# A change to a kernel

A Trainium2 kernel in raw Bass. Each change is traced through the code before it is run; then its result is given, and at the end why.

## The inputs

From the reference program:

~~~python
D_MODEL = 1024
BATCH = 1
SEQ = 512
DEPTH = 2
HEAD_DIM = 64
ROPE_THETA = 10000.0
NORM_EPS = 1e-6
BLOCK = 128
A_HEADS = 6
IDX_HEADS = 8
IDX_DIM = 64
TOPK_MAX = 256
B_GROUPS = ((128, 1), (512, 4), (2048, 16))
B_HEADS_PER_GROUP = 4
B_HEADS = B_HEADS_PER_GROUP * len(B_GROUPS)
C_HEADS = 8
C_KV_HEADS = 2
C_WINDOW = 128
N_BRANCHES = 3
D_FF = 4 * D_MODEL
IN_WIDTHS = (A_HEADS * HEAD_DIM, HEAD_DIM, HEAD_DIM,
             IDX_HEADS * IDX_DIM, IDX_DIM, IDX_HEADS,
             B_HEADS * HEAD_DIM, B_HEADS * HEAD_DIM, B_HEADS * HEAD_DIM,
             C_HEADS * HEAD_DIM, C_KV_HEADS * HEAD_DIM, C_KV_HEADS * HEAD_DIM,
             N_BRANCHES * D_MODEL)
IN_WIDTH = sum(IN_WIDTHS)
SB_HEADS = 4
MLA_HEADS = 4
RWKV_HEADS = 8
SB_WIDTH = SB_HEADS * HEAD_DIM
MLA_WIDTH = MLA_HEADS * HEAD_DIM
RWKV_WIDTH = RWKV_HEADS * HEAD_DIM
MIX_WIDTH = SB_WIDTH + MLA_WIDTH + RWKV_WIDTH
MLA_Q_LORA = 192
MLA_KV_LORA = 128
MLA_NOPE_DIM = 64
MLA_ROPE_DIM = 32
def setup_inputs(seed=0):
    out = dict(first_inputs(seed))
    for name, value in second_inputs(seed + 1).items():
        if name != "x":
            out[name + "_2"] = value
    return out
def setup_inputs(seed=0):
    import zlib
    import numpy as np
    out = dict(_drawn_inputs(seed))
    spreads = {}
    factors = {'idx_k_norm': 3.262,
     'sinks': 8.0,
     'mla_q_norm_2': 8.0,
     'mla_kv_norm_2': 8.0,
     'rwkv_w2_2': 3.809,
     'rwkv_a0_2': 6.695,
     'rwkv_gn_g_2': 8.0,
     'rwkv_gn_b_2': 8.0,
     'ffn_conv_b_2': 8.0}
    for name, (base, spread) in spreads.items():
        noise = np.random.default_rng([zlib.crc32(name.encode()), seed]).standard_normal(out[name].shape)
        drawn = base * np.exp(spread * noise) if base else spread * noise
        out[name] = __import__('jax').numpy.asarray(drawn.astype(out[name].dtype))
    for name, factor in factors.items():
        out[name] = (out[name] * factor).astype(out[name].dtype)
    return out
~~~

## The kernel

This version passes the check below. Parts that the changes do not touch are left out, as marked.

~~~python
from contextlib import ExitStack
import numpy as np
import concourse.bass as bass
from concourse import mybir
F32 = mybir.dt.float32
F32R = mybir.dt.float32r
I32 = mybir.dt.int32
ALU = mybir.AluOpType
ACT = mybir.ActivationFunctionType
AX_X = mybir.AxisListType.X
P = 128
L = 512
# ... lines 13 to 16 left out
HD = 64
A_HEADS, IDX_HEADS, B_GROUP_HEADS, C_HEADS = 6, 8, 4, 8
# ... lines 19 to 21 left out
NEG = -1.0e30
# ... lines 23 to 47 left out
QW = NOPE + RD
PAIRS, CH = 4, 64
NCH = L // CH
# ... lines 51 to 64 left out
(C2_CAUSAL, C2_SBKEEP, C2_SBNEG, C2_TRI, C2_RW, C2_ND, C2_NO, C2_NDT, C2_I4, C2_RESET, C2_COS, C2_SIN) = (
    514, 1026, 1154, 1282, 1410, 1922, 2050, 2178, 2690, 3202, 3714, 4226)
# ... lines 67 to 70 left out
    def up(self, instruction, by=1):
        instruction.then_inc(self.sem, by)
        self.n += by
        return self.sem, self.base + self.n
class Banks:
    def __init__(self, start=0):
        self.fills, self.at, self.next = [start] * 8, {}, 0
    def plan(self, name):
        b = self.next
        self.next = (b + 1) % 8
        self.fills[b] += 1
        self.at[name] = (b, self.fills[b], 0)
    def plan_body(self, names, times):
        at = []
        before = list(self.fills)
# ... lines 86 to 94 left out
def build(nc, d, debug=False, stop=None):
    ctx = ExitStack()
    with ctx:
# ... lines 98 to 109 left out
        cst = place("cst", 4096, 4800)
# ... lines 111 to 113 left out
        ps = ctx.enter_context(nc.psum_tensor("ps", [P, 8, L], F32))
        full = [sem(f"bank{b}_full") for b in range(8)]
        read = [sem(f"bank{b}_read") for b in range(8)]
# ... lines 117 to 122 left out
        S = {n: sem(n) for n in (
            "rope_arg", "rope_sin", "squared", "root", "normed", "swapped", "roped", "ik_squared", "ik_normed",
            "relued", "iscored", "mask_ready", "row_min", "exped", "den_ready", "scaled", "sink_exped", "pt_kept", "o_kept",
            "gate_kept", "gated", "merged_ready", "h_ready", "hidden_kept", "slab_used",
# ... lines 127 to 133 stand in the diff
            nc.gpsimd.sem_clear(range(nums[0], nums[-1] + 1))
            nc.all_engine_barrier()
        ident = cst[:, C1_ID:C1_ID + P]
        ones = cst[:, C1_ONE:C1_ONE + P]
        blk = cst[:, C1_BLK:C1_BLK + P]
        causal = cst[:, C1_CAUSAL:C1_CAUSAL + P]
# ... lines 140 to 152 left out
        def weight_room(tag, at, raws, width=2048):
# ... lines 154 to 157 left out
        with nc.Block() as block:
            @block.sync
            def _(sy):
                for c in range(DC):
                    sy.dma_start(h[:, c, :], d["x"][c]).then_inc(loaded, 16)
                sy.dma_start(cst[:, 0:N_C1], d["cst1"]).then_inc(loaded, 16)
                sy.dma_start(swp[:, 0, :].bitcast(I32), d["pos"]).then_inc(loaded, 16)
            @block.vector
            def _(dve):
# ... lines 167 to 176 left out
                for dst, quarter in ((sin, 0.0), (cos, 0.25)):
# ... lines 178 to 192 left out
                    nc.vector.tensor_scalar(dst, dst, -3.1415925, None, ALU.max).then_inc(S["rope_arg"], 1)
                dve.wait_ge(S["rope_sin"], 2)
                nc.vector.tensor_scalar(sin, sin, cst[:, C1_SIGN:C1_SIGN + 1], None, ALU.mult).then_inc(dve_own, 1)
            @block.scalar
            def _(act):
                for n, dst in enumerate((sin, cos)):
                    act.wait_ge(S["rope_arg"], n + 1)
                    nc.scalar.activation(dst, dst, ACT.Sin).then_inc(S["rope_sin"], 1)
        close_block()
        def bank_to_fill(pe, jobs, name, it=None):
            b, n, per = jobs.at[name]
            if per:
                pe.wait_ge(read[b], it * per + (n - 1))
            elif n > 1:
                pe.wait_ge(read[b], n - 1)
            return b
        def bank_filled(eng, jobs, name, it=None):
            b, n, per = jobs.at[name]
            eng.wait_ge(full[b], it * per + n if per else n)
            return b
        def read_of(jobs, name, it=None):
            b, n, per = jobs.at[name]
            return read[b], (it * per + n if per else n)
# ... lines 216 to 231 left out
        def norm_apply(dve, jobs, name, gain, own, roots, r, x, dst=None):
            b = bank_filled(dve, jobs, name)
            nc.vector.tensor_scalar(r, ps[:, b, :], 1.0 / D, 1e-6, ALU.mult, ALU.add).then_inc(read[b], 1)
# ... lines 235 to 242 left out
        def split_u_hi(act, x):
            for c in range(DC):
                act.wait_ge(S["normed"], c + 1)
                nc.scalar.activation(u_hi[:, c, :], x[:, c % 4, :], ACT.Copy).then_inc(S["u_hi"], 1)
# ... lines 247 to 251 left out
        def split_w_hi(act, W, k, count, width=2048):
            raw, hi, lo = W
            nc.scalar.activation(hi[:, k % 2, 0:width], raw[:, k % raw.shape[1], 0:width], ACT.Copy).then_inc(S["w_hi"], 1)
        def split_w_lo(dve, W, k, count, width=2048):
            raw, hi, lo = W
            dve.wait_ge(S["w_hi"], count)
            nc.vector.tensor_tensor(lo[:, k % 2, 0:width], raw[:, k % raw.shape[1], 0:width],
                                    hi[:, k % 2, 0:width].bitcast(F32), ALU.subtract).then_inc(S["w_lo"], 1)
# ... lines 260 to 263 left out
        def dense_tile(pe, jobs, name, W, k, half, first_wait=None, it=None, x=None, first=0):
# ... lines 265 to 268 left out
            for c in range(DC):
                if first_wait is not None:
                    pe.wait_ge(first_wait, c + 1 + first)
# ... lines 272 to 274 left out
        with nc.Fori(0, DEPTH) as layer:
# ... lines 276 to 296 left out
            with nc.Block() as block:
# ... lines 298 to 331 left out
                def _(act, jobs=jobs):
# ... lines 333 to 337 left out
                    def swap(i, src):
# ... lines 339 to 342 left out
                        for q in range(4):
                            o = q ^ 1
                            nc.scalar.activation(swp[32 * q:32 * q + 32, i % 2, :], src[32 * o:32 * o + 32, :],
                                                 ACT.Copy).then_inc(S["swapped"], 1)
# ... lines 347 to 359 left out
                    for s in range(N_V1):
                        for tb in range(TB):
# ... lines 362 to 365 left out
                            else:
                                nc.scalar.activation(av[:, tb, :], ps[:, b, 0:HD], ACT.Copy)
                                nc.scalar.activation(cv[:, tb, :], ps[:, b, HD:3 * HD], ACT.Copy)
                                nc.scalar.activation(iw[:, tb, :], ps[:, b, 3 * HD:3 * HD + IDX_HEADS], ACT.Copy,
                                                     scale=IDX_HEADS ** -0.5).then_inc(read[b], 1)
# ... lines 371 to 441 left out
            with nc.Block() as block:
# ... lines 443 to 508 left out
                def _(act, jobs=jobs):
                    i = 0
                    for b in range(1, TB):
                        for hd in range(IDX_HEADS):
# ... lines 513 to 515 left out
                            nc.scalar.activation(rel[:, i % 2, 0:(b + 1) * P], ps[:, bank, 0:(b + 1) * P], ACT.Relu,
                                                 scale=HD ** -0.5).then_inc(read[bank], 1)
# ... lines 518 to 557 left out
                def _(dve, jobs=jobs):
# ... lines 559 to 594 left out
                    for s0, s1, s2, s3, s4 in steps():
                        if s0 is not None:
# ... lines 597 to 614 left out
                            first = mn if br == "A" else part[:, 0:1]
                            t = nc.vector.tensor_tensor_reduce(out=sc[:, k % 4, 0:w0], in0=ps[:, bank, 0:w0], in1=mask,
                                                               scale=-(HD ** -0.5), scalar=-NEG, op0=ALU.add, op1=ALU.min,
# ... lines 618 to 806 left out
                            dense_tile(pe, jobs, ("up", t), WF, t // 2, t % 2, it=hf)
# ... lines 808 to 883 left out
        jobs = Banks()
# ... lines 885 to 903 left out
        rr, rk, rv = (rw_in[:, PAIRS * i:PAIRS * (i + 1), :] for i in range(3))
# ... lines 905 to 925 left out
        with nc.Fori(0, DEPTH) as layer:
# ... lines 927 to 931 left out
            with nc.Block() as block:
# ... lines 933 to 963 left out
                def _(act, jobs=jobs):
# ... lines 965 to 976 left out
                    for t in range(N_T2):
                        b = bank_filled(act, jobs, ("t", t))
                        if t < T2_RW:
                            dst = [sbqk[:, 0, :], sbqk[:, 1, :], sbqk[:, 2, :], sbqk[:, 3, :], cq[:, 0, :], cq[:, 1, :],
# ... lines 981 to 1046 left out
            with nc.Block() as block:
                @block.tensor
                def _(pe, jobs=jobs):
# ... lines 1050 to 1072 left out
                    for m, s in steps2():
# ... lines 1074 to 1079 left out
                        if s[1] is not None:
# ... lines 1081 to 1083 left out
                            for c in range(TB):
                                b = bank_to_fill(pe, jobs, ("later", hd, c))
                                for c2 in range(c, TB):
                                    i = nc.tensor.matmul(ps[:, b, (c2 - c) * P:L - c * P],
                                                         cst[:, C2_TRI:C2_TRI + P] if c2 == c else ones,
                                                         x[:, ZO[c2]:ZO[c2 + 1]], start=(c2 == c), stop=(c2 == TB - 1),
                                                         skip_group_check=True)
                                i.then_inc(full[b], 1)
                        if s[2] is not None:
# ... lines 1093 to 1095 left out
                            for c in range(TB):
                                i = nc.tensor.matmul(ps[half(hd), b, c * P:L], sbv[:, c, hd * HD:(hd + 1) * HD],
                                                     zs[hd % 2][:, ZO[c]:ZO[c + 1]], start=(c == 0), stop=(c == TB - 1),
                                                     skip_group_check=True)
# ... lines 1100 to 1132 left out
                def _(act, jobs=jobs):
# ... lines 1134 to 1139 left out
                    for hd in range(MLA_HEADS):
                        b = bank_filled(act, jobs, ("q", hd))
                        nc.scalar.activation(mq[0:QW, hd, :], ps[0:QW, b, :], ACT.Copy).then_inc(read[b], 1)
                        b = bank_filled(act, jobs, ("k", hd))
                        nc.scalar.activation(mk[0:HD, hd, :], ps[0:HD, b, :], ACT.Copy).then_inc(read[b], 1)
                    for tb in range(TB):
                        b = bank_filled(act, jobs, ("mv", tb))
                        nc.scalar.activation(mv[:, tb, :], ps[:, b, 0:256], ACT.Copy).then_inc(read[b], 1)
                    own = Signal(act_own)
                    for m, s in steps2():
                        if s[0] is not None:
# ... lines 1151 to 1155 left out
                            act.wait_ge(*own.up(nc.scalar.activation(x, x, ACT.Exp, scale=-1.0)))
# ... lines 1157 to 1166 left out
                        if m[1] is not None:
# ... lines 1168 to 1170 left out
                            nc.scalar.activation(sc2[:, k % 4, 0:w], sc2[:, k % 4, 0:w], ACT.Exp, bias=small[:, k % 4:k % 4 + 1],
                                                 scale=-1.0, accum_out=small[:, 4 + k % 4:5 + k % 4]).then_inc(S["exped"], 1)
                        if m[2] is not None:
# ... lines 1174 to 1179 left out
                            nc.scalar.activation(pt2[:, k % 2, 0:w], ps[:, b, 0:w], ACT.Copy).then_inc(read[b], 1)
                        if m[3] is not None:
# ... lines 1182 to 1184 left out
                            nc.scalar.activation(o2_hi[half(hd), 2 + hd // 2, tb * P:(tb + 1) * P], ps[half(hd), b, 0:P],
                                                 ACT.Copy).then_inc(S["o_kept"], 1)
# ... lines 1187 to 1213 left out
                def _(dve, jobs=jobs):
# ... lines 1215 to 1218 left out
                    for i, (name, n) in enumerate((("cq_sum", Q_LORA), ("ckv_sum", P))):
                        b = bank_filled(dve, jobs, name)
                        nc.vector.tensor_scalar(mrs[:, i, :], ps[:, b, :], 1.0 / n, 1e-6, ALU.mult, ALU.add).then_inc(read[b], 1)
# ... lines 1222 to 1230 left out
                    nc.vector.tensor_tensor(kr, kr, krs[64:96, :], ALU.add).then_inc(S["kr_ready"], 1)
                    for hd in range(MLA_HEADS):
                        b = bank_filled(dve, jobs, ("qs", hd))
                        tmp = msq[64:96, hd % 2, :]
# ... lines 1235 to 1238 left out
                        nc.vector.tensor_tensor(tmp, ps[64:96, b, :], sn, ALU.mult).then_inc(read[b], 1)
# ... lines 1240 to 1243 left out
                        nc.vector.tensor_tensor(x, x, tmp, ALU.add).then_inc(S["q_ready"], 1)
                    for m, s in steps2():
# ... lines 1246 to 1254 left out
                        if m[0] is not None:
# ... lines 1256 to 1261 left out
                            nc.vector.tensor_tensor_reduce(out=sc2[:, k % 4, 0:w], in0=ps[:, b, 0:w],
                                                           in1=cst[:, C2_CAUSAL + L - w:C2_CAUSAL + L],
                                                           scale=-(QW ** -0.5), scalar=-NEG, op0=ALU.add, op1=ALU.min,
# ... lines 1265 to 1270 left out
                        if s[1] is not None:
                            hd = s[1]
                            for c in range(TB):
                                b = bank_filled(dve, jobs, ("later", hd, c))
                                x = zs[hd % 2][:, ZO[c]:ZO[c + 1]]
                                nc.vector.tensor_tensor(x, x, ps[:, b, 0:L - c * P], ALU.subtract).then_inc(read[b], 1)
# ... lines 1277 to 1281 left out
                        if s[2] is not None:
# ... lines 1283 to 1286 left out
                            nc.vector.tensor_tensor(o2_lo[half(hd), hd // 2, :], ps[half(hd), b, :],
                                                    o2_hi[half(hd), hd // 2, :].bitcast(F32), ALU.subtract).then_inc(read[b], 1)
                        if m[3] is not None:
# ... lines 1290 to 1294 left out
                            x = (half(hd), 2 + hd // 2, slice(tb * P, (tb + 1) * P))
                            nc.vector.tensor_tensor(o2_lo[x], ps[half(hd), b, 0:P], o2_hi[x].bitcast(F32), ALU.subtract)\
                              .then_inc(read[b], 1)
            close_block()
            alpha, beta = place("alpha", 17352, PAIRS, L)[:, :, :], place("beta", 19400, PAIRS, L)[:, :, :]
# ... lines 1300 to 1302 left out
            both = lambda name, at0, at1, *shape: [place(f"{name}{i}", at, *shape) for i, at in enumerate((at0, at1))]
            xs = both("xs", IN2, 21448, PAIRS, 2 * P)
            x3 = both("x3", IN2 + 1024, 22472, 3, PAIRS * P)
            xt = both("xt", IN2 + 2560, 24008, PAIRS, 3 * P)
            m4 = both("m4", 25544, 27592, PAIRS, 4 * P)
            inv = [place(f"inv{i}", 29640 + 512 * i, L)[:, :] for i in range(2)]
            state, rbuf, xbuf = (place(n, 30664 + 512 * i, L)[:, :] for i, n in enumerate(("state", "rbuf", "xbuf")))
# ... lines 1310 to 1318 stand in the diff
            SOLVE = [
                [("p2", "ndt", "nd", "act"), ("p2t", "nd", "ndt", "dve")],
                [("ip4", "p2t", "p2", "plus"), ("wt", "ip2", "q1", "act")],
                [("et", "ip4", "wt", "dve"), ("e", "wt", "ip4", "act")],
                [("m", "et", "no", "act"), ("mt", "no", "et", "dve")],
                [("m2", "mt", "m", "act"), ("m2t", "m", "mt", "dve")],
                [("im4", "m2t", "m2", "plus"), ("f1", "im2", "q2", "act")],
                [("ft", "im4", "f1", "act")],
# ... lines 1327 to 1333 stand in the diff
                    jobs.plan((name, p))
# ... lines 1335 to 1359 stand in the diff
                    pe.wait_ge(*read_of(jobs, (x, c)))
            def chain_pe(pe, jobs, c, what):
                q = c % 2
                b = bank_to_fill(pe, jobs, (what, c))
                if what == "r":
                    pe.wait_ge(S["state_ready"], c + 1)
                    pe.wait_ge(*read_of(jobs, ("first", c, PAIRS - 1)))
                    pe.wait_ge(*read_of(jobs, ("second", c, PAIRS - 1)))
                    pe.wait_ge(S["solved"], PAIRS * (c + 1))
                if what == "x":
                    pe.wait_ge(*read_of(jobs, ("inv", c)))
# ... lines 1371 to 1373 left out
                for p in range(PAIRS):
                    out = ps[:, b, p * P:(p + 1) * P]
                    bt, kt, vt = (xt[q][:, p, i * P:(i + 1) * P] for i in range(3))
                    al, rho = xs[q][:, p, 0:P], xs[q][:, p, P:2 * P]
                    mb, gt, mk2 = (m4[q][:, p, i * P:(i + 1) * P] for i in (1, 2, 3))
                    pairs = {"r": [(al, pr(state, p)), (gt, vt)],
                             "x": [(pr(inv[q], p), pr(rbuf, p))],
                             "t": [(bt, pr(xbuf, p)), (kt, vt)],
                             "y": [(pr(state, p), rho), (pr(xbuf, p), mb), (vt, mk2)]}[what]
                    for i, (lhs, rhs) in enumerate(pairs):
                        m = nc.tensor.matmul(out, lhs, rhs, start=(p == 0 and i == 0),
# ... lines 1385 to 1398 stand in the diff
                    sy.dma_start(lora, d["w2"][bass.ds(layer, 1), S2_LORA, :, 0:1024].rearrange("a p c -> p (a c)"))\
                      .then_inc(loaded, 16)
                    sy.wait_ge(loaded, 16)
                @block.tensor
                def _(pe, jobs=jobs):
                    pe.wait_ge(loaded, 16)
                    pe.wait_ge(S["lora_in"], 1)
                    for name, rows, src in (("w", slice(0, 64), wdad), ("a", slice(64, 128), wdad)):
                        for p in range(PAIRS):
                            b = bank_to_fill(pe, jobs, (name, p))
                            nc.tensor.matmul(ps[:, b, :], lora[rows, p * P:(p + 1) * P], src[rows, :], start=True, stop=True)\
                              .then_inc(full[b], 1)
                    for name, src, sig in (("kk", w4t, "kk_sq"), ("bonus", bonus, "first_masked")):
                        for p in range(PAIRS):
# ... lines 1413 to 1434 stand in the diff
                                    for x in (lhs, rhs):
# ... lines 1436 to 1446 stand in the diff
                            if sig is None:
                                pe.wait_ge(*read_of(jobs, ("y", NCH - 1)))
                            else:
                                pe.wait_ge(S[sig], p + 1)
                            nc.tensor.matmul(ps[:, b, :], blk, src[:, p, :], start=True, stop=True).then_inc(full[b], 1)
                    for p in range(PAIRS):
                        b = bank_to_fill(pe, jobs, ("g", p))
# ... lines 1454 to 1456 left out
                def _(act, jobs=jobs):
# ... lines 1458 to 1465 left out
                    for p in range(PAIRS):
                        nc.scalar.activation(w4t[:, p, :], rk[:, p, :], ACT.Square, scale=prm_col(P2_KK + p))\
# ... lines 1468 to 1471 left out
                    act.wait_ge(S["decayed"], PAIRS)
                    act.wait_ge(S["decayed"], PAIRS + 1)
                    nc.scalar.activation(w2t, w3t, ACT.Exp).then_inc(S["chunk_in"], 1)
# ... lines 1475 to 1492 stand in the diff
                                    b = bank_filled(act, jobs, (what, c - 1))
                                    nc.scalar.activation(rbuf if what == "r" else xbuf, ps[:, b, :], ACT.Copy,
# ... lines 1495 to 1504 stand in the diff
                    for p in range(PAIRS):
                        act.wait_ge(*read_of(jobs, ("var", p)))
                        nc.scalar.activation(w3t[:, p, :], w3t[:, p, :], ACT.Sqrt).then_inc(S["root"], 1)
                    for p in range(PAIRS):
                        act.wait_ge(*read_of(jobs, ("g", p)))
                        nc.scalar.activation(o2_hi[:, 4 + p, :], w1t[:, p, :], ACT.Copy).then_inc(S["o_kept"], 1)
                @block.gpsimd
                def _(pool, jobs=jobs):
# ... lines 1513 to 1540 stand in the diff
                    chain = lambda i: dve.wait_ge(*own.up(i))
                    for p in range(PAIRS):
                        b = bank_filled(dve, jobs, ("kk", p))
                        nc.vector.tensor_scalar(w6t[:, p, :], ps[:, b, :], 1e-12, None, ALU.max).then_inc(read[b], 1)
# ... lines 1545 to 1547 left out
                    for p in range(PAIRS):
                        nc.vector.tensor_tensor_scan(w3t[:, p, :], cst[:, C2_RESET:C2_RESET + L], w1t[:, p, :], 0.0,
                                                     ALU.mult, ALU.add).then_inc(S["decayed"], 1)
                    dve.wait_ge(S["decayed"], PAIRS)
                    nc.vector.tensor_tensor(w1t, w3t, w1t, ALU.subtract).then_inc(S["decayed"], 1)
                    dve.wait_ge(S["kk_root"], PAIRS)
                    chain(nc.vector.reciprocal(w6t, w6t))
                    for p in range(PAIRS):
                        i = own.up(nc.vector.scalar_tensor_tensor(alpha[:, p, :], rk[:, p, :], prm_col(P2_KK + p), w6t[:, p, :],
# ... lines 1557 to 1567 left out
                    for p in range(PAIRS):
                        nc.vector.scalar_tensor_tensor(bonus[:, p, :], rr[:, p, :], prm_col(P2_RK + p), rk[:, p, :],
# ... lines 1570 to 1572 left out
                    chain(nc.vector.tensor_copy(dend, w2t[:, :, CH - 1:L:CH]))
                    nc.vector.tensor_tensor(rr, rr, w2t, ALU.mult).then_inc(S["decayed"], 1)
                    dve.wait_ge(S["chunk_in"], 2)
                    chain(nc.vector.tensor_tensor(beta, beta, w3t, ALU.mult))
                    chain(nc.vector.tensor_tensor(rk, rk, w3t, ALU.mult))
                    dve.wait_ge(S["chunk_in"], 3)
                    chain(nc.vector.tensor_tensor(alpha, alpha, w1t, ALU.mult))
                    for p in range(PAIRS):
                        b = bank_filled(dve, jobs, ("bonus", p))
                        nc.vector.tensor_tensor(bonus[:, p, :], ps[:, b, :], rv[:, p, :], ALU.mult).then_inc(read[b], 1)
                    for p in range(PAIRS):
                        dve.wait_ge(*read_of(jobs, ("bonus", p)))
# ... lines 1585 to 1619 stand in the diff
                                b = bank_filled(dve, jobs, ("t", c - 1))
                                nc.vector.tensor_tensor(state, state, ps[:, b, :], ALU.add).then_inc(read[b], 1)
                                dve.wait_ge(*read_of(jobs, ("t", c - 1)))
# ... lines 1623 to 1628 stand in the diff
                          .then_inc(read[b], 1)
                    for p in range(PAIRS):
                        b = bank_filled(dve, jobs, ("var", p))
                        nc.vector.tensor_scalar(w3t[:, p, :], ps[:, b, :], 1.0 / HD, 64e-5, ALU.mult, ALU.add).then_inc(read[b], 1)
# ... lines 1633 to 1638 left out
                    for p in range(PAIRS):
                        i = own.up(nc.vector.scalar_tensor_tensor(w1t[:, p, :], w1t[:, p, :], prm_col(P2_GNB + p), bonus[:, p, :],
                                                                  ALU.add, ALU.add))
# ... lines 1642 to 1645 left out
                    for p in range(PAIRS):
                        dve.wait_ge(S["o_kept"], p + 1)
                        nc.vector.tensor_tensor(o2_lo[:, 4 + p, :], w1t[:, p, :], o2_hi[:, 4 + p, :].bitcast(F32), ALU.subtract)\
                          .then_inc(S["ln_out"], 1)
# ... lines 1650 to 1677 left out
            def ln_act(act, i):
# ... lines 1679 to 1683 left out
                for c in range(DC):
                    act.wait_ge(S["normed"], DC * i + c + 1)
                    g = (P2_LN1B, P2_LN2B)[i] + c
                    nc.scalar.activation(h[:, c, :], h[:, c, :], ACT.Identity, bias=prm_col(g)).then_inc(S["ln_out"], 1)
                    if i == 0 and c > 0:
                        act.wait_ge(S["ln_out"], c)
                        nc.scalar.activation(u_hi[:, c - 1, :], h[:, c - 1, :], ACT.Copy).then_inc(S["u_hi"], 1)
                if i == 0:
                    act.wait_ge(S["ln_out"], DC)
                    nc.scalar.activation(u_hi[:, DC - 1, :], h[:, DC - 1, :], ACT.Copy).then_inc(S["u_hi"], 1)
            def ln_dve(dve, i, own):
# ... lines 1695 to 1697 left out
                for c in range(DC):
                    nc.vector.tensor_tensor(h[:, c, :], h[:, c, :], nx, ALU.add).then_inc(S["centered"], 1)
                b = bank_filled(dve, jobs, f"var{i + 1}")
                nc.vector.tensor_scalar(nrm, ps[:, b, :], 1.0 / D, 1e-5, ALU.mult, ALU.add).then_inc(read[b], 1)
# ... lines 1702 to 1713 left out
            with nc.Block() as block:
# ... lines 1715 to 1744 left out
                            dense_tile(pe, jobs, ("up", j), W2, j, 1, it=it)
# ... lines 1746 to 1748 left out
                        dense_tile(pe, jobs, ("up", 4 + j), W2, j, 1)
# ... lines 1750 to 1773 left out
                def _(act, jobs=jobs):
# ... lines 1775 to 1782 left out
                    def pair(j, k, it, seq):
                        b = bank_filled(act, jobs, ("conv", j), it)
                        act.wait_ge(S["gelu"], seq + 1)
                        nc.scalar.activation(cv2, ps[:, b, :], ACT.Identity, bias=col(P2_CB, k),
                                             scale=col(P2_CW + 2 * FF2, k)).then_inc(S["mixed"], 1)
# ... lines 1788 to 1791 left out
                        nc.scalar.activation(at(hid2_hi, k), ge, ACT.Copy).then_inc(S["m_hi"], 1)
# ... lines 1793 to 1823 left out
                def _(dve, jobs=jobs):
# ... lines 1825 to 1836 left out
                    def pair(j, k, it, seq):
# ... lines 1838 to 1840 left out
                        nc.vector.scalar_tensor_tensor(x[:, 1:L], ps[:, b, 0:L - 1], col(P2_CW + FF2, k), x[:, 1:L],
                                                       ALU.mult, ALU.add).then_inc(dve_own, 1)
# ... lines 1843 to 1950 left out
def _second_constants():
# ... lines 1952 to 1966 left out
    c[:, C2_NDT:C2_NDT + 4 * P] = np.tile((a < b) & near, (1, 4))
# ... lines 1968 to 1997 left out
        for n, at in (("rwkv_mu", P2_MU), ("rwkv_w0", P2_W0), ("rwkv_a0", P2_A0), ("rwkv_k_k", P2_KK), ("rwkv_k_a", P2_KA),
                      ("rwkv_r_k", P2_RK), ("rwkv_gn_g", P2_GNG), ("rwkv_gn_b", P2_GNB), ("mla_kv_norm", P2_KVN),
                      ("ln1_g", P2_LN1G), ("ln1_b", P2_LN1B), ("ln2_g", P2_LN2G), ("ln2_b", P2_LN2B),
                      ("ffn_conv_w", P2_CW), ("ffn_conv_b", P2_CB)):
# ... lines 2002 to 2020 left out
~~~

## The check

Each version is built for the chip and then run in the instruction-level simulator with its race detector on. The run must end, and the outputs must be finite and agree with the reference within bounds. A version can fail by a data race, a semaphore race, a deadlock, NaN or inf, wrong values, a read of memory that it has not written, or a refusal by the build. The simulator fills memory that was never written with NaN and refuses most reads of bytes that still belong to an earlier tile. The race detector takes semaphore waits and drains, with what follows from them, as order. Queue order serves between TensorE's matmuls and transposes, except in the row-tile case below; on another engine it does not order a compute instruction's write after an earlier compute instruction's read, whatever the distance. It also counts as data races, when nothing orders them, two engines on one PSUM bank and 32-partition quadrant, reads included; two matmuls from different row tiles of one tiling mode into one bank and quadrant; and two Pool instructions in which different Q7 cores both read or both write the same 16 partitions, the cores being counted from each operand's start partition. A wait on an engine's compute instruction covers its earlier compute instructions. Most reads of SBUF or PSUM bytes last written under another tensor's name are refused, padding included.

## Change 1, to the kernel above

~~~diff
--- before.py
+++ after.py
@@ -127,7 +127,7 @@
             "mixed", "w_hi", "w_lo", "sq_used", "u_hi", "u_lo", "m_hi", "m_lo", "down_read", "relu_kept", "hid_sq", "prm_ready", "roots2", "mla_normed", "mla_squared", "kr_ready", "q_ready", "k_ready",
             "sb_abs", "sb_soft", "sb_masked", "sb_arg", "sb_weight", "centered", "shifted", "act_act", "gelu", "lora_in",
             "wa_ready", "kk_sq", "kk_root", "decayed", "chunk_in", "expanded", "first_masked", "sq_plus", "nd_ready",
-            "solved", "rv", "ln_out", "zeroed", "state_ready")}
+            "solved", "alpha_in", "rv", "ln_out", "zeroed", "state_ready")}
         def close_block():
             nums = [s.num for s in sems]
             assert nums == list(range(nums[0], nums[0] + len(nums)))
@@ -1310,9 +1310,12 @@
             dend = place("dend", 32200, PAIRS, NCH)[:, :, :]
             lora = place("lora", IN2 + 4096, 1024)[:, :]
             rs = place("rs", 32232, 16 * 512)[:, :]
-            names = ("nd", "no", "ndt", "q1", "p2", "ip2", "p2t", "ip4", "wt", "et", "e", "m", "mt", "q2", "m2", "m2t")
+            names = ("nd0", "no0", "ndt0", "q10", "nd1", "no1", "ndt1", "q11", "p2", "ip2", "p2t", "ip4", "wt", "et", "e", "mt")
             tmp = {n: rs[:, 512 * i:512 * (i + 1)] for i, n in enumerate(names)}
-            tmp.update(im2=tmp["p2"], im4=tmp["p2t"], f1=tmp["ip2"], ft=tmp["ip4"])
+            tmp.update(im2=tmp["p2"], im4=tmp["p2t"], f1=tmp["ip2"], ft=tmp["ip4"], m2=tmp["wt"], m2t=tmp["et"],
+                       m=tmp["p2t"], q2=tmp["ip4"])
+            def T(name, c):
+                return tmp[name + str(c % 2) if name in ("nd", "no", "ndt", "q1") else name]
             i4 = cst[:, C2_I4:C2_I4 + 512]
             def pr(x, p):
                 return x[:, p * P:(p + 1) * P]
@@ -1327,7 +1330,8 @@
                 [("inv", "e", "ft", "dve")],
             ]
             AFTER = {"p2": ("ip2", ALU.add), "mt": ("q2", ALU.subtract), "m2": ("im2", ALU.add)}
-            CHAIN = {1: "r", 2: "x", 3: "t", 4: "y"}
+            CHAIN = {0: "r", 1: "x", 2: "t", 3: "y"}
+            FRONT = {4: (0,), 5: (1,), 6: (2,), 7: (3,)}
             jobs = Banks()
             for name in ("w", "a"):
                 for p in range(PAIRS):
@@ -1335,25 +1339,28 @@
             for name in ("kk", "bonus"):
                 for p in range(PAIRS):
                     jobs.plan((name, p))
+            def plan_front(c, pairs):
+                for p in pairs:
+                    jobs.plan(("first", c, p))
+                    jobs.plan(("second", c, p))
+            plan_front(0, range(PAIRS))
             for c in range(NCH + 1):
-                if c < NCH:
-                    for p in range(PAIRS):
-                        jobs.plan(("first", c, p))
-                        jobs.plan(("second", c, p))
                 for s in range(len(SOLVE)):
                     if c < NCH:
                         for res, *_ in SOLVE[s]:
                             jobs.plan((res, c))
                     if c > 0 and s in CHAIN:
                         jobs.plan((CHAIN[s], c - 1))
+                    if c + 1 < NCH and s in FRONT:
+                        plan_front(c + 1, FRONT[s])
             for name in ("mean", "var", "g"):
                 for p in range(PAIRS):
                     jobs.plan((name, p))
             def wait_operand(pe, jobs, c, x):
-                if x in ("nd", "no"):
+                if x in ("nd", "no", "ndt"):
                     pe.wait_ge(*read_of(jobs, ("second", c, PAIRS - 1)))
-                elif x == "ndt" or x == "q1":
-                    pe.wait_ge(S["nd_ready"], 2 * c + (1 if x == "ndt" else 2))
+                elif x == "q1":
+                    pe.wait_ge(S["nd_ready"], c + 1)
                 elif x in ("ip2", "q2", "im2"):
                     pe.wait_ge(S["sq_plus"], 3 * c + ("ip2", "q2", "im2").index(x) + 1)
                 else:
@@ -1385,14 +1392,47 @@
                                              stop=(p == PAIRS - 1 and i == len(pairs) - 1), skip_group_check=True)
                 m.then_inc(full[b], 1)
             def expand(pool, c):
+                for i, src in enumerate((beta, rk, rv)):
+                    for hh in range(2):
+                        dst = x3[c % 2][:, i, :].rearrange("p (a b) -> p a b", b=P)[:, :, 64 * hh:64 * hh + 64]
+                        nc.gpsimd.tensor_scalar(dst, src[:, :, c * CH:(c + 1) * CH], cst[:, hh:hh + 1], None, ALU.mult)\
+                          .then_inc(S["expanded"], 1)
+            def expand_act(act, c):
+                for src, at in ((alpha, 0), (rr, P)):
+                    for hh in range(2):
+                        nc.scalar.activation(xs[c % 2][:, :, at + 64 * hh:at + 64 * hh + 64], src[:, :, c * CH:(c + 1) * CH],
+                                             ACT.Copy, scale=cst[:, hh:hh + 1]).then_inc(S["alpha_in"], 1)
+            def front_pe(pe, jobs, c, pairs):
+                pe.wait_ge(S["expanded"], 6 * (c + 1))
+                pe.wait_ge(S["alpha_in"], 4 * (c + 1))
                 q = c % 2
-                t = slice(c * CH, (c + 1) * CH)
-                blocks = [x3[q][:, i, :].rearrange("p (a b) -> p a b", b=P) for i in range(3)]
-                for src, dst, at in ((alpha, xs[q], 0), (rr, xs[q], P), (beta, blocks[0], 0), (rk, blocks[1], 0),
-                                     (rv, blocks[2], 0)):
-                    for hh in range(2):
-                        nc.gpsimd.tensor_scalar(dst[:, :, at + 64 * hh:at + 64 * hh + 64], src[:, :, t],
-                                                cst[:, hh:hh + 1], None, ALU.mult).then_inc(S["expanded"], 1)
+                for p in pairs:
+                    b = bank_to_fill(pe, jobs, ("first", c, p))
+                    bt, kt, vv = (pr(x3[q][:, i, :], p) for i in range(3))
+                    nc.tensor.matmul(ps[:, b, 0:256], bt, xs[q][:, p, :], start=True, stop=False, skip_group_check=True)
+                    nc.tensor.matmul(ps[:, b, 256:512], kt, xs[q][:, p, :], start=False, stop=True, skip_group_check=True)\
+                      .then_inc(full[b], 1)
+                    b = bank_to_fill(pe, jobs, ("second", c, p))
+                    for i, v in enumerate((bt, kt, vv)):
+                        nc.tensor.transpose(ps[:, b, i * P:(i + 1) * P], v, ident)
+                    nc.tensor.matmul(ps[:, b, 384:512], xs[q][:, p, 0:P], bt, start=True, stop=True,
+                                     skip_group_check=True).then_inc(full[b], 1)
+            def front_dve(dve, jobs, c, pairs, own):
+                for p in pairs:
+                    b = bank_filled(dve, jobs, ("first", c, p))
+                    own.up(nc.vector.tensor_tensor(pr(T("ndt", c), p), ps[:, b, 0:P], cst[:, C2_NDT:C2_NDT + P], ALU.mult))
+                    nc.vector.tensor_tensor(m4[c % 2][:, p, :], ps[:, b, :], cst[:, C2_RW:C2_RW + 512], ALU.mult)\
+                      .then_inc(read[b], 1)
+                    b = bank_filled(dve, jobs, ("second", c, p))
+                    own.up(nc.vector.tensor_tensor(pr(T("nd", c), p), ps[:, b, 384:512], cst[:, C2_ND:C2_ND + P], ALU.mult))
+                    dve.wait_ge(*read_of(jobs, ("first", c, p)))
+                    nc.vector.tensor_tensor(pr(T("no", c), p), ps[:, b, 384:512], cst[:, C2_NO:C2_NO + P], ALU.mult)\
+                      .then_inc(S["solved"], 1)
+            def front_act(act, jobs, c, pairs):
+                for p in pairs:
+                    b = bank_filled(act, jobs, ("second", c, p))
+                    act.wait_ge(S["solved"], PAIRS * c + p + 1)
+                    nc.scalar.activation(xt[c % 2][:, p, :], ps[:, b, 0:384], ACT.Copy).then_inc(read[b], 1)
             with nc.Block() as block:
                 @block.sync
                 def _(sy, jobs=jobs):
@@ -1413,22 +1453,8 @@
                             b = bank_to_fill(pe, jobs, (name, p))
                             pe.wait_ge(S[sig], p + 1)
                             nc.tensor.matmul(ps[:, b, :], blk, src[:, p, :], start=True, stop=True).then_inc(full[b], 1)
+                    front_pe(pe, jobs, 0, range(PAIRS))
                     for c in range(NCH + 1):
-                        q = c % 2
-                        if c < NCH:
-                            pe.wait_ge(S["expanded"], 10 * (c + 1))
-                            for p in range(PAIRS):
-                                b = bank_to_fill(pe, jobs, ("first", c, p))
-                                bt, kt, vv = (pr(x3[q][:, i, :], p) for i in range(3))
-                                nc.tensor.matmul(ps[:, b, 0:256], bt, xs[q][:, p, :], start=True, stop=False,
-                                                 skip_group_check=True)
-                                nc.tensor.matmul(ps[:, b, 256:512], kt, xs[q][:, p, :], start=False, stop=True,
-                                                 skip_group_check=True).then_inc(full[b], 1)
-                                b = bank_to_fill(pe, jobs, ("second", c, p))
-                                for i, v in enumerate((bt, kt, vv)):
-                                    nc.tensor.transpose(ps[:, b, i * P:(i + 1) * P], v, ident)
-                                nc.tensor.matmul(ps[:, b, 384:512], xs[q][:, p, 0:P], bt, start=True, stop=True,
-                                                 skip_group_check=True).then_inc(full[b], 1)
                         for s in range(len(SOLVE)):
                             if c < NCH:
                                 for res, lhs, rhs, _ in SOLVE[s]:
@@ -1436,11 +1462,13 @@
                                         wait_operand(pe, jobs, c, x)
                                     b = bank_to_fill(pe, jobs, (res, c))
                                     for p in range(PAIRS):
-                                        m = nc.tensor.matmul(ps[:, b, p * P:(p + 1) * P], pr(tmp[lhs], p), pr(tmp[rhs], p),
+                                        m = nc.tensor.matmul(ps[:, b, p * P:(p + 1) * P], pr(T(lhs, c), p), pr(T(rhs, c), p),
                                                              start=(p == 0), stop=(p == PAIRS - 1), skip_group_check=True)
                                     m.then_inc(full[b], 1)
                             if c > 0 and s in CHAIN:
                                 chain_pe(pe, jobs, c - 1, CHAIN[s])
+                            if c + 1 < NCH and s in FRONT:
+                                front_pe(pe, jobs, c + 1, FRONT[s])
                     for name, src, sig in (("mean", y, None), ("var", w2t, "squared")):
                         for p in range(PAIRS):
                             b = bank_to_fill(pe, jobs, (name, p))
@@ -1475,18 +1503,17 @@
                     act.wait_ge(S["decayed"], PAIRS + 2)
                     nc.scalar.activation(w3t, w3t, ACT.Exp, scale=-1.0).then_inc(S["chunk_in"], 1)
                     nc.scalar.activation(w1t, w1t, ACT.Exp).then_inc(S["chunk_in"], 1)
+                    act.wait_ge(S["zeroed"], 1)
+                    expand_act(act, 0)
+                    expand_act(act, 1)
+                    front_act(act, jobs, 0, range(PAIRS))
                     for c in range(NCH + 1):
-                        if c < NCH:
-                            for p in range(PAIRS):
-                                b = bank_filled(act, jobs, ("second", c, p))
-                                act.wait_ge(S["solved"], PAIRS * c + p + 1)
-                                nc.scalar.activation(xt[c % 2][:, p, :], ps[:, b, 0:384], ACT.Copy).then_inc(read[b], 1)
                         for s in range(len(SOLVE)):
                             if c < NCH:
                                 for res, _, _, who in SOLVE[s]:
                                     if who == "act":
                                         b = bank_filled(act, jobs, (res, c))
-                                        nc.scalar.activation(tmp[res], ps[:, b, :], ACT.Copy).then_inc(read[b], 1)
+                                        nc.scalar.activation(T(res, c), ps[:, b, :], ACT.Copy).then_inc(read[b], 1)
                             if c > 0 and s in CHAIN:
                                 what = CHAIN[s]
                                 if what in "rx":
@@ -1495,10 +1522,14 @@
                                                          scale=-1.0 if what == "r" else 1.0).then_inc(read[b], 1)
                                 if what == "y":
                                     b = bank_filled(act, jobs, (what, c - 1))
+                                    if c + 1 < NCH:
+                                        expand_act(act, c + 1)
                                     src = ps[:, b, :].rearrange("p (a b) -> p a b", b=P)
                                     t = slice((c - 1) * CH, c * CH)
                                     nc.scalar.activation(y[0:64, :, t], src[0:64, :, 0:64], ACT.Copy)
                                     nc.scalar.activation(y[64:128, :, t], src[64:128, :, 64:128], ACT.Copy).then_inc(read[b], 1)
+                            if c + 1 < NCH and s in FRONT:
+                                front_act(act, jobs, c + 1, FRONT[s])
                     for p in range(PAIRS):
                         act.wait_ge(*read_of(jobs, ("mean", p)))
                         nc.scalar.activation(w2t[:, p, :], w1t[:, p, :], ACT.Square).then_inc(S["squared"], 1)
@@ -1513,28 +1544,11 @@
                     pool.wait_ge(S["zeroed"], 1)
                     nc.gpsimd.memset(state, 0.0).then_inc(S["state_ready"], 1)
                     expand(pool, 0)
-                    for c in range(NCH + 1):
-                        ndt = tmp["ndt"]
-                        if c < NCH:
-                            pool.wait_ge(*read_of(jobs, ("second", c, PAIRS - 1)))
-                            pool.wait_ge(S["solved"], PAIRS * (c + 1))
-                            nc.gpsimd.tensor_tensor(ndt.rearrange("p (a b) -> p a b", b=P), m4[c % 2][:, :, 0:P],
-                                                    cst[:, C2_NDT:C2_NDT + 512].rearrange("p (a b) -> p a b", b=P), ALU.mult)\
-                              .then_inc(S["nd_ready"], 1)
-                            pool.wait_ge(S["nd_ready"], 2 * c + 1)
-                            nc.gpsimd.tensor_tensor(tmp["q1"], i4, ndt, ALU.subtract).then_inc(S["nd_ready"], 1)
-                        for s in range(len(SOLVE)):
-                            if c < NCH:
-                                for res, *_ in SOLVE[s]:
-                                    if res in AFTER:
-                                        dst, op = AFTER[res]
-                                        pool.wait_ge(*read_of(jobs, (res, c)))
-                                        nc.gpsimd.tensor_tensor(tmp[dst], i4, tmp[res], op).then_inc(S["sq_plus"], 1)
-                            if s == 5 and c + 1 < NCH:
-                                if c > 0:
-                                    b, n, _ = jobs.at["y", c - 1]
-                                    pool.wait_ge(full[b], n)
-                                expand(pool, c + 1)
+                    for c in range(NCH):
+                        if c + 1 < NCH:
+                            expand(pool, c + 1)
+                        pool.wait_ge(S["solved"], PAIRS * (c + 1))
+                        nc.gpsimd.tensor_tensor(T("q1", c), i4, T("ndt", c), ALU.subtract).then_inc(S["nd_ready"], 1)
                 @block.vector
                 def _(dve, jobs=jobs):
                     own = Signal(dve_own)
@@ -1585,35 +1599,24 @@
                     dve.wait_ge(S["decayed"], PAIRS + 2)
                     chain(nc.vector.tensor_copy(small[:, 40:41], bonus[:, 0, 0:1]))
                     nc.vector.tensor_copy(small[:, 41:42], small[:, 40:41]).then_inc(S["zeroed"], 1)
+                    front_dve(dve, jobs, 0, range(PAIRS), own)
                     for c in range(NCH + 1):
-                        q = c % 2
-                        if c < NCH:
-                            if c > 0:
-                                b, n, _ = jobs.at["inv", c - 1]
-                                dve.wait_ge(full[b], n)
-                            for p in range(PAIRS):
-                                b = bank_filled(dve, jobs, ("first", c, p))
-                                nc.vector.tensor_tensor(m4[q][:, p, :], ps[:, b, :], cst[:, C2_RW:C2_RW + 512], ALU.mult)\
-                                  .then_inc(read[b], 1)
-                                dve.wait_ge(*read_of(jobs, ("first", c, p)))
-                                b = bank_filled(dve, jobs, ("second", c, p))
-                                own.up(nc.vector.tensor_tensor(pr(tmp["nd"], p), ps[:, b, 384:512], cst[:, C2_ND:C2_ND + P], ALU.mult))
-                                nc.vector.tensor_tensor(pr(tmp["no"], p), ps[:, b, 384:512], cst[:, C2_NO:C2_NO + P], ALU.mult)\
-                                  .then_inc(S["solved"], 1)
                         for s in range(len(SOLVE)):
                             if c < NCH:
                                 for res, _, _, who in SOLVE[s]:
-                                    if who == "act":
-                                        continue
-                                    b = bank_filled(dve, jobs, (res, c))
-                                    dst = inv[q] if res == "inv" else tmp[res]
-                                    if who == "plus":
-                                        i = nc.vector.tensor_tensor(dst, ps[:, b, :], i4, ALU.add)
-                                    else:
-                                        i = nc.vector.tensor_copy(dst, ps[:, b, :])
-                                    i.then_inc(read[b], 1)
-                            if c > 0 and s in CHAIN and CHAIN[s] == "y" and c < NCH:
-                                pass
+                                    b = bank_filled(dve, jobs, (res, c)) if who != "act" or res in AFTER else None
+                                    if who != "act":
+                                        dst = inv[c % 2] if res == "inv" else T(res, c)
+                                        if who == "plus":
+                                            i = nc.vector.tensor_tensor(dst, ps[:, b, :], i4, ALU.add)
+                                        else:
+                                            i = nc.vector.tensor_copy(dst, ps[:, b, :])
+                                        i.then_inc(read[b], 1)
+                                for res, *_ in SOLVE[s]:
+                                    if res in AFTER:
+                                        dst, op = AFTER[res]
+                                        nc.vector.tensor_tensor(tmp[dst], i4, ps[:, jobs.at[res, c][0], :], op)\
+                                          .then_inc(S["sq_plus"], 1)
                             if c > 0 and s in CHAIN and CHAIN[s] == "y":
                                 b, n, _ = jobs.at["y", c - 1]
                                 dve.wait_ge(full[b], n)
@@ -1623,6 +1626,8 @@
                                 st = state.rearrange("p (a b) -> p a b", b=P)
                                 nc.vector.tensor_tensor(st, st, dend[:, :, c - 1:c].to_broadcast([P, PAIRS, P]), ALU.mult)\
                                   .then_inc(S["state_ready"], 1)
+                            if c + 1 < NCH and s in FRONT:
+                                front_dve(dve, jobs, c + 1, FRONT[s], own)
                     for p in range(PAIRS):
                         b = bank_filled(dve, jobs, ("mean", p))
                         nc.vector.scalar_tensor_tensor(w1t[:, p, :], ps[:, b, :], -1.0 / HD, y[:, p, :], ALU.mult, ALU.add)\
~~~

### Trace

**Step 1. The hunks in order.**
- H1: new semaphore `alpha_in`.
- H2: `names` holds `nd`, `no`, `ndt`, `q1` twice, by parity of c, still 16 slots of 512. New aliases: `m2`=`wt`, `m2t`=`et`, `m`=`p2t`, `q2`=`ip4`. `T(name, c)` picks the slot.
- H3: `CHAIN` moves to steps 0 to 3; `FRONT` puts pair s−4 of chunk c+1 at steps 4 to 7.
- H4: the bank plan follows that order; `ndt` is awaited through `("second", c, 3)`; `q1` through `nd_ready` ≥ c+1.
- H5: `expand` keeps beta, rk, rv on Pool (6 increments); `expand_act` writes `xs` on ScalarE (4 on `alpha_in`); `front_pe`, `front_dve`, `front_act` are new; `ndt` now comes from PSUM on VectorE.
- H6, H7: TensorE calls `front_pe` and uses `T`.
- H8, H9: ScalarE calls `expand_act` 0, 1, then c+1 at "y", and `front_act`.
- H10: the Pool loop keeps `expand` and `q1` only.
- H11: VectorE calls `front_dve` and takes over the `AFTER` operations, reading `ps[:, jobs.at[res, c][0], :]`.
- H12: `front_dve` for c+1.

**Step 2. Banks, first trips.** `Banks()` starts at bank 0. "w" takes 0–3, "a" 4–7, "kk" 0–3, "bonus" 4–7 (fills 1, 1, 2, 2). `plan_front(0, …)` takes eight banks: first/second pair p at 2p and 2p+1, fill 3. For c=0: `p2` bank 0, `p2t` 1, `ip4` 2, `wt` 3, `et` 4, `e` 5, `m` 6, `mt` 7, all fill 4. Then `m2` bank 0 (fill 5), `m2t` 1, first(1,0) 2, second(1,0) 3. TensorE walks the order of the plan, and all three engines look up bank and fill by name, so names and fills match.

**Step 3. Counts.** TensorE waits `expanded` ≥ 6(c+1) and `alpha_in` ≥ 4(c+1): 6 and 4 for chunk 0, 48 and 32 for chunk 7. Pool runs `expand` for 0..7 (48). ScalarE runs `expand_act` 0, 1, then c+1 for c=1..6, which gives 32. `nd_ready` rises once per chunk against c+1. `sq_plus` rises in the order ip2, q2, im2, three per chunk. `solved` rises four per chunk. Each has one incrementing engine. The counts agree.

**Step 4. Build legality.** `nc.vector.tensor_tensor(tmp[dst], i4, ps[...], op)` has one PSUM input. The Trainium skill, "PSUM — Partial Sum Buffer", allows VectorE at most one tensor input from PSUM, and this meets it. Pool touches only `x3`, `cst` and `rs`, all SBUF. `expand_act` uses a `[128,1]` scale `cst[:, hh:hh + 1]` with Copy on a 3-D view of 4×64. `rs` keeps its size. No printed operand points to a refusal.

**Step 5. Is the moved `AFTER` read kept apart from ScalarE's read of the same bank?** Take `("p2", "ndt", "nd", "act")`, c=0, bank 0, fill 4.
- TensorE: four matmuls, `m.then_inc(full[b], 1)`, so `full[0]` = 4.
- ScalarE: `bank_filled(act, jobs, (res, c))` waits `full[0]` ≥ 4, then `activation(T(res, c), ps[:, b, :], ACT.Copy).then_inc(read[b], 1)` reads all 128 partitions of bank 0.
- VectorE: `who != "act" or res in AFTER` is true for `p2`, so it waits `full[0]` ≥ 4. For `p2t` it waits `full[1]` ≥ 4 and copies bank 1. Then the second loop issues `tensor_tensor(tmp["ip2"], i4, ps[:, 0, :], ALU.add)`.

The removed Pool block had `pool.wait_ge(*read_of(jobs, (res, c)))` and read `tmp[res]` in SBUF. That wait left with the block, and VectorE has no wait on `read[0]` ≥ 4.

Does `full[1]` ≥ 4 carry ScalarE's copy? Before `p2t`, TensorE waits for operands `nd`, `ndt` through `read_of(("second", 0, 3))`, which is `read[7]` ≥ 3, and `bank_to_fill` waits `read[1]` ≥ 3. Both come from `front_act` copies that precede the `p2` copy on ScalarE. Neither covers it.

In the other direction, ScalarE waits only on `full[0]` before its copy, never on `sq_plus`. So two engines read bank 0, all four quadrants, with no order. The check counts that as a data race, reads included. The same page states that a ScalarE read with a VectorE read on one bank and quadrant raises a collision and can return wrong data. The fault follows from the waits alone and holds on every schedule.

**Step 6. The other `AFTER` entries.** `m2` is also "act": bank 0, fill 5 for c=0, the same unordered pair. Both pairs repeat for c=1..7. `mt` is "dve", so both readers are VectorE, but `read[7]` rises on the `tensor_copy`, before the `q2` read. Bank 7 is next filled by first(1,1) at step 5, after `f1` has waited `sq_plus` ≥ 2 for `q2`; that closes it for c=0. The refill of bank 0 by `m2` follows `wt`, which waited `sq_plus` ≥ 1.

**Step 7. `front_dve` and `front_act`.** On a "first" bank, VectorE writes `ndt`, then `m4` with `read[b]`; the increment covers the earlier read. On a "second" bank, VectorE reads 384:512 twice, the last raising `solved`; ScalarE waits `solved` ≥ 4c+p+1 before reading 0:384. Those two are ordered. TensorE's wait on ScalarE's `read` of second(c,3) therefore covers `ndt`, `nd` and `no`. Whether `C2_RW`'s first mask times `C2_NDT` equals `C2_NDT` alone rests on constants left out.

**Step 8. Pool without its "y" wait.** `expand(pool, 1)` writes `x3[1]`, by that name untouched so far in the block, and follows Pool's wait on `zeroed`. `expand(pool, 2)` rewrites `x3[0]` after `solved` ≥ 4, which follows `full` of second(0,3), the last TensorE read of `x3[0]`; the chain reads `xs`, `xt`, `m4`, not `x3`. `q1` for c=2 reuses slot `q10` after `solved` ≥ 12, which follows front(2), issued by TensorE after `wt` of chunk 0. Both close.

**Step 9. `expand_act`.** Chunks 0 and 1 follow `act.wait_ge(S["zeroed"], 1)`, raised by VectorE after the writes of `alpha` and `rr`. At c=1, step 3, chunk 2 overwrites `xs[0]` after `bank_filled(act, jobs, ("y", 0))`, and "y" is the last reader of `rho`. TensorE needs it at step 4, and ScalarE reaches it without waiting on step 4, so no cycle forms.

**Step 10. Aliases.** `m` overwrites `p2t`, last read by the `ip4` matmul, earlier than `full` of `m`. `q2` overwrites `ip4`, read by `et` and `e` at step 2. `m2`, `m2t` overwrite `wt`, `et`, last read at steps 2 and 3. `im4` overwrites `m` after `m2t` has read it. `ft` overwrites `q2` after `f1`. Each write follows a later `full`, and all live under `rs`.

**Step 11. Weighing.** Counts, aliases and the moved expansions hold. The unordered ScalarE and VectorE reads of the `p2` bank in step 5 are certain and arise at chunk 0, step 0, before any later suspicion. The run is expected to stop there with a PSUM bank data race.

Verdict before the run: it fails with a data race (chance of passing: 4 in 100).

### Result

The version failed with a data race.

~~~text
PsumBankConflict: PSUM bank conflict (core 0): DVE READ(ps) and the earlier Activation READ(ps) both use PSUM bank 0, partitions 0-31, and nothing orders them: the earlier instruction is Activation instruction #1420 and engine DVE is only synchronized with Activation instructions through #1419.
Prior Instruction I-10819 : ACT Activation wait:S[bank0_full]>=4 out=[dt.float32@rs_9237_set+4096:[[8192, 128], [1, 512]]] in=[dt.float32@ps_set:[[4096, 128], [1, 512]], 0, 1, 0] func=ActivationFunctionType.Copy  update:S[bank0_read]++1
Current Instruction I-11294 : DVE TensorTensor out=[dt.float32@rs_9237_set+4608:[[8192, 128], [1, 512]]] in=[dt.float32@cst_50_set+2690:[[4800, 128], [1, 512]], dt.float32@ps_set:[[4096, 128], [1, 512]]] op=AluOpType.add  update:S[sq_plus]++1
~~~

## Trying a fix

Step 5 found it: ScalarE instruction #1420 is the p2 copy behind `bank0_full` ≥ 4, and the DVE add with `sq_plus` reads bank 0 knowing ScalarE only through #1419. VectorE must wait for `read_of(jobs, (res, c))`; inside the AFTER loop that also mends `m2`.

~~~diff
--- before.py
+++ after.py
@@ -1616,4 +1616,5 @@
                                     if res in AFTER:
                                         dst, op = AFTER[res]
+                                        dve.wait_ge(*read_of(jobs, (res, c)))
                                         nc.vector.tensor_tensor(tmp[dst], i4, ps[:, jobs.at[res, c][0], :], op)\
                                           .then_inc(S["sq_plus"], 1)
~~~

The wait puts each VectorE read after ScalarE's copy; for `mt` it waits on VectorE's own increment. No cycle arises, since ScalarE needs only `full` there. `read` still rises before the VectorE read, but the bank's next fill comes eight jobs later, after `wt` or `f1` waited `sq_plus`, so ScalarE's next read is ordered too. Counts stay. The remaining risk is a hidden fault, likeliest the `C2_NDT` mask without `C2_RW`, whose constants are left out. Chance of passing: 85 in 100.

The patched version passed the check.

The patched version passed the check; it was not run on a chip. The patch cures the fault: the VectorE sums for `ip2` and `im2` now follow ScalarE's copies. It gives up the overlap of those two reads and keeps the moved sums. For `mt`, which VectorE itself copies, the new wait is not needed, since one engine makes both reads. The forecast's doubt about the `C2_NDT` mask rested on left-out constants; the pass settles it in the simulator.

## Why change 1 failed

The rule is in the message and in the Trainium skill, "PSUM — Partial Sum Buffer": two engines may not access one bank and 32-partition quadrant at once, reads included. Before the change Pool did this sum from SBUF `tmp[res]`, after `pool.wait_ge(*read_of(jobs, (res, c)))`.

A chip would be harmed whenever the two reads overlap: that page reports a collision error and wrong read data; the overlap on a chip is not run.

The trace in hindsight. Step 5 decided it, with the right bank, fill and pair of instructions. Step 6 is false in one place: "Bank 7 is next filled by first(1,1)". At `SOLVE` step 5 the plan gives `im4` bank 4, `f1` 5, first(1,1) 6 and second(1,1) 7; the next fill of bank 7 still follows the wait of `f1` on `sq_plus` ≥ 2, so the closure stands. The patched version keeps the `ndt` mask, so its pass in the simulator settles the doubt of step 7, which rested on left-out constants. "untouched so far in the block" in step 8 rested on left-out lines. Step 4's list "Pool touches only `x3`, `cst` and `rs`" is too short: Pool also reads `beta`, `rk` and `rv` and clears `state`; its conclusion stands, as the patched version builds with the same Pool code.

To carry over. When an operation is moved to another engine and its input changes from an SBUF copy to the PSUM bank itself, list every engine that reads that fill of the bank. A shared wait on the fill semaphore does not order a ScalarE read against a VectorE read; one must be ordered after the other, by a wait on its increment or on something that follows from it.
